# A change to a kernel

A Trainium2 kernel in Tile. Each change is traced through the code before it is run; then its result is given, and at the end why.

## The inputs

From the reference program:

~~~python
D_MODEL = 1024
BATCH = 1
SEQ = 512
DEPTH = 2
GRID_W = 64
CTX_LEN = 256
EPS = 1e-6
FOURIER_HEADS = 4
FOURIER_HEAD_DIM = D_MODEL // 8
FOURIER_WIDTH = FOURIER_HEADS * FOURIER_HEAD_DIM
HEAD_DIM = 64
N_Q_HEADS = (D_MODEL // 2) // HEAD_DIM
N_KV_HEADS = 2
GQA_GROUP = N_Q_HEADS // N_KV_HEADS
ATTN_WIDTH = N_Q_HEADS * HEAD_DIM
KV_WIDTH = N_KV_HEADS * HEAD_DIM
Q_END = FOURIER_WIDTH + ATTN_WIDTH
IN_WIDTH = Q_END + 2 * KV_WIDTH
MIX_WIDTH = FOURIER_WIDTH + ATTN_WIDTH
WINDOW = 128
BLOCK = 128
ROPE_THETA = 10000.0
POOL_WINDOWS = (2, 4, 8, 16)
POOL_GROUP = D_MODEL // len(POOL_WINDOWS)
FFN_HIDDEN = ((-(-8 * D_MODEL // 3)) + 255) // 256 * 256
N_EVEN = (DEPTH + 1) // 2
N_ODD = DEPTH // 2
kernel_name = "hybrid_fourier_window_pool_dit"
_drawn_inputs = setup_inputs
def setup_inputs(seed: int = 0) -> dict:
    key = jax.random.key(seed)
    ks = jax.random.split(key, 18)
    f32 = jnp.float32
    def nrm(k, shape, s=1.0):
        return s * jax.random.normal(k, shape, f32)
    return {
        'x': nrm(ks[0], (BATCH, SEQ, D_MODEL)),
        'c': nrm(ks[1], (BATCH, D_MODEL)),
        'ctx': nrm(ks[2], (BATCH, CTX_LEN, D_MODEL)),
        'c_ctx': nrm(ks[3], (D_MODEL,)),
        'ada_w': nrm(ks[4], (DEPTH, D_MODEL, 6 * D_MODEL), 0.5 * D_MODEL ** -0.5),
        'ada_b': nrm(ks[5], (DEPTH, 6 * D_MODEL), 0.02),
        'norm_mix_g': 1.0 + nrm(ks[6], (DEPTH, D_MODEL), 0.05),
        'norm_ffn_g': 1.0 + nrm(ks[7], (DEPTH, D_MODEL), 0.05),
        'mix_in_w': nrm(ks[8], (N_EVEN, D_MODEL, IN_WIDTH), D_MODEL ** -0.5),
        'mix_out_w': nrm(ks[9], (N_EVEN, MIX_WIDTH, D_MODEL), MIX_WIDTH ** -0.5),
        'attn_sink': nrm(ks[10], (N_EVEN, N_Q_HEADS), 0.5),
        'pool_w': nrm(ks[11], (N_ODD, len(POOL_WINDOWS), POOL_GROUP, POOL_GROUP), POOL_GROUP ** -0.5),
        'pool_scale': 1.0 + nrm(ks[12], (N_ODD, D_MODEL), 0.1),
        'ffn_w1': nrm(ks[13], (DEPTH, D_MODEL, FFN_HIDDEN), D_MODEL ** -0.5),
        'ffn_w3': nrm(ks[14], (DEPTH, D_MODEL, FFN_HIDDEN), D_MODEL ** -0.5),
        'ffn_w2': nrm(ks[15], (DEPTH, FFN_HIDDEN, D_MODEL), FFN_HIDDEN ** -0.5),
        'final_g': 1.0 + nrm(ks[16], (D_MODEL,), 0.05),
    }
def setup_inputs(seed=0):
    import zlib
    import numpy as np
    out = dict(_drawn_inputs(seed))
    spreads = {}
    factors = {'ctx': 3.798, 'norm_mix_g': 3.625, 'norm_ffn_g': 2.669, 'attn_sink': 8.0}
    for name, (base, spread) in spreads.items():
        noise = np.random.default_rng([zlib.crc32(name.encode()), seed]).standard_normal(out[name].shape)
        drawn = base * np.exp(spread * noise) if base else spread * noise
        out[name] = __import__('jax').numpy.asarray(drawn.astype(out[name].dtype))
    for name, factor in factors.items():
        out[name] = (out[name] * factor).astype(out[name].dtype)
    return out
~~~

## The kernel

This version passes the check below. Parts that the changes do not touch are left out, as marked.

~~~python
from contextlib import ExitStack
import concourse.bass as bass
import concourse.tile as tile
from concourse import mybir
from concourse.masks import make_identity
from concourse._compat import with_exitstack
F32 = mybir.dt.float32
F32R = mybir.dt.float32r
BF16 = mybir.dt.bfloat16
AF = mybir.ActivationFunctionType
ALU = mybir.AluOpType
AX = mybir.AxisListType
PSUM = bass.MemoryType.PSUM
P = 128
T = 512
L = 256
KT = 8
D = 1024
NHID = 22
GROUPS = [(0, 8), (8, 8), (16, 6)]
QUARTERED = (frozenset(range(6, NHID)), frozenset(range(4, NHID)))
NA = 16
EPS = 1e-6
WINS = (2, 4, 8, 16)
NEG = -1e38
@with_exitstack
def kernel_body(
    ctx: ExitStack,
# ... lines 29 to 50 left out
):
    nc = tc.nc
    cp = ctx.enter_context(tc.tile_pool(name="cp", bufs=1))
    wp_ = ctx.enter_context(tc.tile_pool(name="wp", bufs=3))
    pb = ctx.enter_context(tc.tile_pool(name="pb", bufs=2))
    mm = ctx.enter_context(tc.tile_pool(name="mm", bufs=3, space=PSUM))
    fl = ctx.enter_context(tc.tile_pool(name="fl", bufs=1, space=PSUM))
    wide = ExitStack()
    ss = wide.enter_context(tc.tile_pool(name="ss", bufs=2, space=PSUM))
    def act(out, in_, func=AF.Copy, **kw):
        return nc.scalar.activation(out=out, in_=in_, func=func, **kw)
    DVE, ACT, PE = mybir.EngineType.DVE, mybir.EngineType.Activation, mybir.EngineType.PE
    def last(engine):
        return next(q for q in reversed(nc.cur_bb.bb.instructions) if q.engine == engine)
    def pinned(engine, f, *a):
        with tc.issue_after(last(engine)):
            f(*a)
    def f32(ap):
        return ap.bitcast(F32)
    def big(name):
        return pb.tile([P, 4, T], F32R, tag="b8", bufs=4, name=name)
    def pick(pool, tag):
        return pb if tag == "tmp" else pool
    cond_sb = cp.tile([P, KT, 2], F32, name="cond_sb")
    nc.sync.dma_start(out=cond_sb, in_=cond)
    h = cp.tile([P, KT, T], F32, name="h")
    for i, j in ((0, 2), (2, 4), (4, 6), (6, 8)):
        nc.sync.dma_start(out=h[:, i:j, :], in_=xT[:, i:j, :])
    adaB_sb = cp.tile([P, 2, 48], F32, name="adaB_sb")
    g_sb = cp.tile([P, 6, KT], F32, name="g_sb")
    sink_sb = cp.tile([P, 8], F32, name="sink_sb")
    ones = cp.tile([P, P], F32, name="ones")
    nc.vector.memset(ones, 1.0)
    eps = cp.tile([P, 1], F32, name="eps")
    nc.vector.memset(eps, EPS)
    ident = cp.tile([P, P], F32, name="ident")
    make_identity(nc, ident)
    identb = cp.tile([P, P], BF16, name="identb")
    nc.vector.tensor_copy(identb, ident)
    mask_f = wp_.tile([P, 2, P], F32, tag="whi", bufs=3, name="mask_f")
# ... lines 91 to 95 left out
    mask = cp.tile([P, 2, P], BF16, name="mask")
    nc.vector.tensor_copy(mask, mask_f)
    nsink = cp.tile([P, 8], F32, name="nsink")
    condB = cp.tile([P, D], F32, name="condB")
    def raw_tile(n, name):
        return wp_.tile([P, n], F32, tag="raw", bufs=4, name=name)
    alt = {"pool": None}
    class Stream:
        def __init__(self, units, LD=4, LS=2):
            self.units, self.LD, self.LS, self.raw, self.ready, self.used = units, LD, LS, [], [], 0
            self.whole, self.slots = {i for i, u in enumerate(units) if len(u) > 2}, 0
        def load(self, n):
            while len(self.raw) < min(n, len(self.units)):
                src, m = self.units[len(self.raw)][:2]
                self.raw.append(raw_tile(m, "w_r"))
                nc.sync.dma_start(out=self.raw[-1], in_=src)
        def fill(self, used):
            while len(self.ready) < min(used + self.LS, len(self.units)):
                k = len(self.ready)
                if k in self.whole:
                    break
                self.load(k + 1)
                self.ready.append(self.split(self.raw[k]))
            self.load(used + self.LD)
        def split(self, src):
            n = src.shape[-1]
            hi, lo = self.slots_for(n)
            act(hi, src)
            nc.vector.tensor_tensor(lo, src, f32(hi), op=ALU.subtract)
            return hi, lo
        def slots_for(self, n):
            pool, t = (wp_, "") if alt["pool"] is None or self.slots % 2 == 0 else (alt["pool"], "2")
            self.slots += 1
            return [pool.tile([P, n], F32R, tag=w + t, bufs=3, name=m) for w, m in (("whi", "w_h"), ("wlo", "w_l"))]
        def take(self, n):
            k = len(self.ready)
            self.load(k + n)
            self.ready += [None] * n
            return self.raw[k:k + n]
        def skip(self, n):
            self.used += n
            self.load(self.used + self.LD)
        def get(self):
            self.used += 1
            self.fill(self.used)
            return self.ready[self.used - 1]
        def peek(self, n):
            self.load(self.used + n + 1)
            return self.raw[self.used + n]
    def passes(acc, w, m, start, stop, shared=False):
        (wh, wl), (mh, ml) = w, m
        nc.tensor.matmul(acc, wh, mh, start=start, stop=False, skip_group_check=shared)
        nc.tensor.matmul(acc, wl, mh, start=False, stop=False, skip_group_check=shared)
        nc.tensor.matmul(acc, wh, ml, start=False, stop=stop, skip_group_check=shared)
    def ada_load(src, alloc):
        units = []
        for u in range(4):
            units.append(alloc())
            nc.sync.dma_start(out=units[-1], in_=src[:, 2 * u:2 * u + 2, :].rearrange("p k c -> p (k c)"))
        return units
    def ada_cols(rows, ps2, nt, ncond):
        for t in range(nt):
            nc.tensor.transpose(ps2[:, t * P:(t + 1) * P], rows[:, t * P:(t + 1) * P], ident)
        red = cp.tile([P, nt, ncond], F32, tag=f"adared{nt}", bufs=2, name="red")
        v = ps2.rearrange("p (t g c) -> p t c g", t=nt, g=4, c=32)[:, :, 0:ncond, :]
        nc.vector.tensor_reduce(out=red, in_=v, op=ALU.add, axis=AX.X)
        return red
    ada = [cp.tile([P, 48], F32, name=f"ada{l}") for l in range(2)]
    class AdaCols:
        def __init__(self, blocks):
            self.tasks = [(l, t) for l, t0 in blocks for t in range(t0, t0 + 8)]
            self.raw, self.done, self.alone = [], 0, False
        def load(self, n):
            while len(self.raw) < min(n, len(self.tasks)):
                l, t = self.tasks[len(self.raw)]
                self.raw.append(pf.tile([P, 1024], F32, tag="adar", bufs=1, name="ada_r") if self.alone
                                else raw_tile(1024, "ada_r"))
                nc.sync.dma_start(out=self.raw[-1], in_=adaR[48 * l + t])
        def step(self, ahead=1):
            if self.done == len(self.tasks):
                return
            self.load(self.done + 1)
            (l, t), r = self.tasks[self.done], self.raw[self.done]
            nc.vector.scalar_tensor_tensor(out=r, in0=r, scalar=1.0, in1=condB, op0=ALU.mult, op1=ALU.mult,
                                           accum_out=ada[l][:, t:t + 1])
            self.done += 1
            if t % 8 == 7:
                c = slice(t - 7, t + 1)
                nc.vector.tensor_tensor(ada[l][:, c], ada[l][:, c], adaB_sb[:, l, c], op=ALU.add)
            self.load(self.done + ahead)
    class Norm:
        def __init__(self, pool, n, warm_at=1, sq=("tmp", 8, "tmp", 8), eng=None, direct=1, pool_at=()):
            self.pool_at = pool_at
            self.pool, self.n, self.warm_at, self.sq, self.eng = pool, n, warm_at, sq, eng
            self.nacc, self.parts = KT - direct, []
        def add(self, kt, src):
            sq, n = self.sq, self.n
            tag, bufs = sq[:2] if kt else sq[2:]
            s = pick(self.pool, tag).tile([P, n], F32, tag=tag, bufs=bufs, name="sq")
            if kt in self.pool_at:
                nc.gpsimd.tensor_tensor(s, src, src, op=ALU.mult)
            else:
                act(s, src, AF.Square)
            if kt == self.warm_at:
                warm = cp.tile([P, 1], F32, tag="warm", bufs=2, name="warm")
                act(warm, s[:, 0:1], AF.Sqrt)
            if kt == 0 or kt >= self.nacc:
                self.parts.append(s)
            else:
                (self.eng or nc.vector).tensor_tensor(self.parts[0], self.parts[0], s, op=ALU.add)
        def rstd_cols(self, ps=None):
            if ps is None:
                ps = mm.tile([P, 512], F32, tag="mm", name="nrm_ps")
            nb = self.n // P
            for m, src_ in enumerate(self.parts):
                for b in range(nb):
                    nc.tensor.matmul(ps[:, b:b + 1], src_[:, b * P:(b + 1) * P], ones[:, 0:1],
                                     start=(m == 0 and b == 0), stop=(m == len(self.parts) - 1 and b == nb - 1))
            std = cp.tile([P, nb], F32, tag="stdc", bufs=2, name="std")
            act(std, ps[:, 0:nb], AF.Sqrt, scale=1.0 / D, bias=eps)
            rs = cp.tile([P, nb], F32, tag="stdc", bufs=2, name="rs")
            nc.vector.reciprocal(out=rs, in_=std)
            return rs
        def rstd_short(self):
            rs = self.rstd_cols()
            bc = mm.tile([P, 512], F32, tag="mm", name="bc_ps")
            for b in range(self.n // P):
                nc.tensor.matmul(bc[:, b * P:(b + 1) * P], rs[:, b:b + 1].broadcast_to([P, P]), ident, start=True,
                                 stop=True)
            return bc
        def rstd(self, evac=False, banks=None):
            n, nb = self.n, self.n // P
            R = 32 * nb
            ps = banks[0] if banks else mm.tile([P, 512], F32, tag="mm", name="nrm_ps")
            for m, src_ in enumerate(self.parts):
                for b in range(nb):
                    nc.tensor.matmul(ps[32 * b:32 * b + 32, 0:P], ones[:, 0:32], src_[:, b * P:(b + 1) * P],
                                     start=(m == 0), stop=(m == len(self.parts) - 1), tile_position=(0, 32 * b))
            self.summed = last(PE)
            std = cp.tile([P, P], F32, tag="std", bufs=2, name="std")
            act(std[:R], ps[:R, 0:P], AF.Sqrt, scale=1.0 / D, bias=eps[:R])
            rs = cp.tile([P, P], F32, tag="std", bufs=2, name="rs")
            nc.vector.reciprocal(out=rs[:R], in_=std[:R])
            bc = banks[1] if banks else mm.tile([P, 512], F32, tag="mm", name="bc_ps")
# ... lines 240 to 244 left out
            rstd = self.pool.tile([P, n], F32, tag="Uh" if n == T else "gr", bufs=1, name="rstd")
            act(rstd, bc[:, :n])
            return rstd
    class Lead:
        def __init__(self, l, A, alloc, wb):
            self.l, self.A, self.alloc, self.hs = l, A, alloc, []
            self.wb = [wb[:, 0:P], wb[:, P:2 * P]]
        def shift(self, m, raw):
            for k in range(KT):
                b, r = ada[self.l][:, 24 + k:25 + k], raw[:, k * P:(k + 1) * P]
                if k == 0:
                    nc.vector.tensor_scalar_mul(self.wb[m], r, b)
                else:
                    nc.vector.scalar_tensor_tensor(out=self.wb[m], in0=r, scalar=b, in1=self.wb[m], op0=ALU.mult,
                                                   op1=ALU.add)
        def add(self, kt):
            hi, lo = self.alloc(kt, 0), self.alloc(kt, 1)
            scaled(h[:, kt, :], self.A[:, kt:kt + 1], hi, lo)
            self.hs.append((hi, lo))
        def product(self):
# ... lines 265 to 267 left out
            self.hp = ss.tile([P, 1024], F32, tag="s", name="h_ps")
# ... lines 269 to 273 left out
            ps = mm.tile([P, 512], F32, tag="mm", name="sh_ps")
            for m in range(2):
                nc.tensor.matmul(ps[:, m:m + 1], self.wb[m], ones[:, 0:1], start=True, stop=True)
            b = cp.tile([P, 2], F32, tag="lb", bufs=1, name="lb")
            act(b, ps[:, 0:2])
            self.b = b
        def result(self, rstd, sf):
            rb = sf("rb")
            act(rb, rstd)
            z1 = sf("z1")
            nc.vector.tensor_tensor(z1, self.hp[:, 0:512], rb, op=ALU.mult)
            si = sf("si")
            act(si, z1, AF.Silu, bias=self.b[:, 0:1])
            z3 = sf("z3")
            nc.vector.tensor_tensor(z3, self.hp[:, 512:1024], rb, op=ALU.mult)
            av = sf("av")
            nc.vector.scalar_tensor_tensor(out=av, in0=z3, scalar=self.b[:, 1:2], in1=si, op0=ALU.add, op1=ALU.mult)
            return av
    def scaled(h_, a, hi, lo):
        act(hi, h_, scale=a)
        nc.vector.scalar_tensor_tensor(out=lo, in0=h_, scalar=a, in1=f32(hi), op0=ALU.mult, op1=ALU.subtract)
    def norm_apply(pool, src, n, rstd, A, B, hi, lo, late=None, u=None):
        if u is None:
            u = pb.tile([P, n], F32, tag="tmp", bufs=8, name="nrm_u")
        nc.vector.scalar_tensor_tensor(out=u, in0=src, scalar=A, in1=rstd, op0=ALU.mult, op1=ALU.mult)
        act(hi, u, AF.Identity, bias=B)
        if late:
            late()
        def low():
            nc.vector.scalar_tensor_tensor(out=lo, in0=u, scalar=B, in1=f32(hi), op0=ALU.add, op1=ALU.subtract)
        if late is None:
            low()
        return low
    def scale_cols(l, t0, gi, name):
        a = cp.tile([P, KT], F32, name=name)
        nc.vector.scalar_tensor_tensor(out=a, in0=ada[l][:, t0:t0 + KT], scalar=1.0, in1=g_sb[:, gi, :],
                                       op0=ALU.add, op1=ALU.mult)
        return a
    def ffn_units(l):
        u = []
        for gi, (j0, nj) in enumerate(GROUPS):
            for j in range(j0, j0 + nj):
                whole = (True,) if j in QUARTERED[l] else ()
                u += [(w1[l, j], 1024) + whole, (w3[l, j], 1024) + whole]
            u += [(w2a[l, gi, dt] if gi < 2 else w2b[l, dt], nj * P) for dt in range(KT)]
        return u
    def wo_unit(dt, half):
        return wo[dt][:, half * 512:half * 512 + 512], 512
    ws = Stream([(wf[i], 1024) for i in range(4)] + [wo_unit(dt, half) for half in range(2) for dt in range(KT)]
                + ffn_units(0) + [(wp[0], 1024), (wp[1], 1024)] + ffn_units(1))
    with ExitStack() as es:
        pa = es.enter_context(tc.tile_pool(name="pa", bufs=1))
        pt = es.enter_context(tc.tile_pool(name="pt", bufs=2))
        def sl(name, n=512, dt=F32, tag="tmp", bufs=8):
            return pick(pt, tag).tile([P, n], dt, tag=tag, bufs=bufs, name=name)
        condS = sl("condS", n=256, tag="gr", bufs=1).rearrange("p (k c) -> p k c", k=KT)
        nc.vector.memset(condS, 0.0)
        act(condS[:, :, 0:2], cond_sb, AF.Silu)
        warm = cp.tile([P, 1], F32, tag="warm", bufs=2, name="warm")
        act(warm, condS[:, 0, 0:1], AF.Sqrt, scale=0.0)
        nx = Norm(pt, T, warm_at=None, direct=3, pool_at=(1, 4))
        for k in range(KT):
            nx.add(k, h[:, k, :])
        xn = []
        s1 = ss.tile([P, 1024], F32, tag="s", name="s_kv")
        s2 = ss.tile([P, 1024], F32, tag="s", name="s_cx")
# ... lines 340 to 342 left out
        XH, XL = [[big(n) for _ in range(2)] for n in ("XH", "XL")]
        perm_sb = pa.tile([P, P], F32, name="perm_sb")
# ... lines 345 to 347 left out
        def unit():
            nu[0] += 1
            return raw_tile(512, "ada_q") if nu[0] % 3 == 0 else sl("ada_q", tag="q", bufs=8)
        adau = []
        def ada_rows(units, ps, n):
            for u, r in enumerate(units):
                for k in range(2):
                    kt = 2 * u + k
                    g = kt % 4
                    nc.tensor.matmul(ps[32 * g:32 * g + 32, :], condS[:, kt, :], r[:, k * n:(k + 1) * n],
                                     start=(kt < 4), stop=(kt >= 4), tile_position=(0, 32 * g))
        def mod_rows(kt):
            ada_rows(adau[kt], misc[:, 0:256], 256)
            rows = sl("rows", n=256)
            act(rows, misc[:, 0:256])
            return rows
        def mod_cols(kt, rows):
            red = ada_cols(rows, misc[:, 256:512], 2, 2)
            m = cp.tile([P, 2, 2], F32, name=f"mcol{kt}")
            b = adaB_sb[:, 0, kt:kt + 9:8]
            nc.vector.tensor_tensor(m, red, b.unsqueeze(2).broadcast_to([P, 2, 2]), op=ALU.add)
            a = cp.tile([P, 2], F32, name=f"acol{kt}")
            nc.vector.tensor_scalar(a, m[:, 1, :], 1.0, g_sb[:, 0, kt:kt + 1], op0=ALU.add, op1=ALU.mult)
            mcols.append((a, m))
        wkv = []
        war = []
        def load_kt(kt):
            raw = sl("wa_r", n=774, tag="d3", bufs=8)[:, 0:768]
            adau.append(ada_load(adaP[kt], unit))
            if kt == 0:
                nc.sync.dma_start(out=adaB_sb, in_=adaB)
                nc.sync.dma_start(out=g_sb, in_=gains)
            nc.sync.dma_start(out=raw, in_=wa[kt])
            war.append(raw)
        wsp = []
        def split_w(kt):
            raw = war[kt]
            wh = wp_.tile([P, 512], F32R, tag="whi", bufs=3, name="wa_h")
            act(wh, raw[:, 0:512])
            wl = wp_.tile([P, 512], F32R, tag="wlo", bufs=3, name="wa_l")
            nc.vector.tensor_tensor(wl, raw[:, 0:512], f32(wh), op=ALU.subtract)
            if kt % 2 == 0:
                wkv.append([sl("wkv", n=640, dt=F32R, tag="p", bufs=10) for _ in range(2)])
            kh, kl = [t[:, (kt % 2) * 256:(kt % 2) * 256 + 256] for t in wkv[-1]]
            act(kh, raw[:, 512:768])
            nc.vector.tensor_tensor(kl, raw[:, 512:768], f32(kh), op=ALU.subtract)
            wsp.append((wh, wl, kh, kl))
        def prep_x(kt):
            a, m = mcols[kt]
            xh, xl = XH[kt // 4][:, kt % 4, :], XL[kt // 4][:, kt % 4, :]
            norm_apply(pt, h[:, kt, :], T, rstd_x, a[:, 0:1], m[:, 0, 0:1], xh, xl)
            xn.append((xh, xl))
        def project_x(kt, tiles):
            wh, wl, kh, kl = wsp[kt]
            for j in tiles:
                if j < 2:
                    w = (kh[:, j * P:(j + 1) * P], kl[:, j * P:(j + 1) * P])
                else:
                    w = (wh[:, (j - 2) * P:(j - 1) * P], wl[:, (j - 2) * P:(j - 1) * P])
                passes(accs[j], w, xn[kt], kt == 0, kt == KT - 1)
        cn = []
        def prep_ctx(kt):
            a, m = mcols[kt]
            c = sl("cn", dt=F32R, tag="gf"[kt % 2], bufs=(2, 4)[kt % 2])
            ch, cl = c[:, 0:L], c[:, L:2 * L]
            norm_apply(pt, ctx_v[kt], L, rstd_c, a[:, 1:2], m[:, 0, 1:2], ch, cl)
            cn.append((ch, cl))
        def project_ctx(kt):
            for j in range(2):
                c0 = (kt % 2) * 256 + j * P
                w = [t[:, c0:c0 + P] for t in wkv[kt // 2]]
                passes(s2[:, j * L:(j + 1) * L], w, cn[kt], kt == 0 and j == 0, kt == KT - 1 and j == 1)
        dh, dl = [], []
        def dft_constants():
            for c0, n in ((0, 772), (772, 774)):
                dr = raw_tile(n, "dft_r")
                nc.sync.dma_start(out=dr, in_=dft[:, c0:c0 + n])
                a = sl("dh", n=774, dt=F32R, tag="d3", bufs=8)
                act(a[:, :n], dr)
                b = sl("dl", n=774, dt=F32R, tag="d3", bufs=8)
                nc.vector.tensor_tensor(b[:, :n], dr, f32(a[:, :n]), op=ALU.subtract)
                dh.append(a)
                dl.append(b)
        acol = AdaCols([(0, 16), (0, 24), (0, 32)])
        for kt in range(3):
            load_kt(kt)
        r0 = last(ACT)
        with tc.issue_after(nx.summed):
            rows = mod_rows(0)
        mod_cols(0, rows)
        a0 = last(DVE)
        prep_x(0)
        with tc.issue_after(a0), tc.issue_after(r0):
# ... lines 441 to 443 left out
        accs += [mm.tile([P, 512], F32, tag="mm", name=f"q_ps{j}") for j in range(3)]
        accs.append(fl.tile([P, 512], F32, tag="fl", name="q_ps3"))
        rows = mod_rows(1)
        for kt in range(KT):
# ... lines 448 to 466 left out
            if kt == 5:
                ncx = Norm(pt, L, sq=("g", 2, "f", 4))
                for k in range(KT):
                    ncx.add(k, ctx_v[k])
# ... lines 471 to 479 left out
        KH = [sl(f"KH{i}", n=774, dt=F32R, tag="d3", bufs=8) for i in range(2)]
        KL = [sl(f"KL{i}", n=774, dt=F32R, tag="d3", bufs=8) for i in range(2)]
        QS = [sl(f"QS{i}", dt=F32R, tag="q", bufs=8) for i in range(8)]
        VS = pa.tile([P, 6, 2, 64], F32, name="VS")
        def take(src, sw):
            r0 = sl("r_0", n=640, tag="p", bufs=10)[:, 0:512]
            act(r0, src)
            return r0, sw
        def swap(r0, sw):
            nc.tensor.matmul(sw, perm_sb, r0, start=True, stop=True)
            t1 = sl("r_t1")
            nc.gpsimd.tensor_tensor(t1, r0, Ct, op=ALU.mult)
            return t1, sw
        def rot(t1, sw):
            t2 = sl("r_t2")
            nc.vector.tensor_tensor(t2, sw, St, op=ALU.mult)
            r = sl("r_r")
            nc.vector.tensor_tensor(r, t1, t2, op=ALU.add)
            return r
        def split_k(src, c0, n):
            for kv in range(2):
                a, b = slice(64 * kv, 64 * kv + 64), slice(64 - 64 * kv, 128 - 64 * kv)
                act(KH[kv][a, c0:c0 + n], src[a, :])
                nc.vector.tensor_tensor(KL[kv][a, c0:c0 + n], src[a, :], f32(KH[kv][a, c0:c0 + n]), op=ALU.subtract)
                act(KH[kv][b, c0:c0 + n], src[a, :])
                act(KL[kv][b, c0:c0 + n], f32(KL[kv][a, c0:c0 + n]))
        def split_q(j, r):
            for kv in range(2):
                a, b = slice(64 * kv, 64 * kv + 64), slice(64 - 64 * kv, 128 - 64 * kv)
                q = QS[4 * kv + j]
                act(q[a, :], r[a, :])
                nc.vector.tensor_tensor(q[b, :], r[a, :], f32(q[a, :]), op=ALU.subtract)
        def values(c, v, vp):
            n = v.shape[-1] // P
            for b in range(n):
                nc.tensor.transpose(vp[:, b * P:(b + 1) * P], v[:, b * P:(b + 1) * P], ident)
            act(VS[:, c:c + n, :, :].rearrange("p b k d -> p (b k d)"), vp)
# ... lines 517 to 536 left out
        def dcon(t, c0, n, rows=P):
            return (dh[t][:rows, c0:c0 + n], dl[t][:rows, c0:c0 + n])
        CD, SD = dcon(0, 0, P), dcon(0, P, P)
        CE = [dcon(0, 256 + 258 * i, 258) for i in range(2)]
        SO = [dcon(1, 258 * i, 258) for i in range(2)]
        RW = dcon(1, 516, 258, rows=2)
        us = []
        def fourier_in(i):
            w = ws.get()
            fp = fl.tile([P, 512], F32, tag="fl", name="f_ps")
            for kt in range(KT):
                s_ = slice(kt * P, (kt + 1) * P)
                passes(fp, (w[0][:, s_], w[1][:, s_]), xn[kt], kt == 0, kt == KT - 1)
                if kt == KT - 1:
                    us.append(sl("f_sb", tag="f", bufs=4))
                    act(us[-1], fp)
                yield
        def fourier_dft(i):
            f = us[i]
            U = sl("U", n=514, tag="ft", bufs=4)
# ... lines 557 to 565 left out
            gp = fl.tile([P, 512], F32, tag="fl", name="g_ps")
# ... lines 567 to 574 left out
            ep = fl.tile([P, 512], F32, tag="fl", name="e_ps")
# ... lines 576 to 587 left out
            op = fl.tile([P, 512], F32, tag="fl", name="o_ps")
# ... lines 589 to 597 left out
        def blocks(i):
            return [b for b in (i - 1, i, i + 1) if 0 <= b < 4]
        def scores(i, jp, s_, st):
# ... lines 601 to 606 left out
            sp = ss.tile([P, 1024], F32, tag="s", name="s_ps")
# ... lines 608 to 623 left out
        def recip(jp, nm, sm):
            d4 = sl("d4", n=4, tag="d4", bufs=2)
            nc.vector.tensor_tensor(d4.rearrange("p (k j) -> p k j", k=2), nm.rearrange("p (k j) -> p k j", k=2),
                                    sink_sb.rearrange("p (k j) -> p k j", k=2)[:, :, 2 * jp:2 * jp + 2], op=ALU.add)
            e4 = sl("e4", n=4, tag="e4", bufs=2)
            act(e4, d4, AF.Exp)
            s4 = sl("s4", n=4, tag="s4", bufs=2)
            nc.vector.tensor_tensor(s4, sm, e4, op=ALU.add)
            r4 = sl("r4", n=4, tag="r4", bufs=4)
            nc.vector.reciprocal(out=r4, in_=s4)
            return r4
        def attn_out(i, jp, st):
            kbs = blocks(i) + [4, 5]
            N = len(kbs)
            nm, sm, Ps = st
            def turn(n):
                tp = mm.tile([P, 512], F32, tag="mm", name="t_ps")
                for c in range(4):
                    nc.tensor.transpose(tp[:, c * P:(c + 1) * P], Ps[c][:, n * P:(n + 1) * P], ident)
                th = sl("th")
                act(th, tp)
                return th
            ops = mm.tile([P, 512], F32, tag="mm", name="pv_ps")
# ... lines 647 to 672 left out
        def mix_part(dt, half, mh, ml):
            w = ws.get()
            acc = (fl if half == 0 else mm).tile([P, 512], F32, tag="fl" if half == 0 else "mm", name="mo_ps")
            for k in range(4):
                s_ = slice(k * P, (k + 1) * P)
                passes(acc, (w[0][:, s_], w[1][:, s_]), (mh[:, k, :], ml[:, k, :]), k == 0, k == 3)
                if k == 3:
                    nc.vector.scalar_tensor_tensor(out=h[:, dt, :], in0=acc, scalar=ada[0][:, 16 + dt:17 + dt],
                                                   in1=h[:, dt, :], op0=ALU.mult, op1=ALU.add)
                yield
        def inputs():
            for n in range(4):
                yield from fourier_in(n)
        def dfts():
            for n in range(4):
                yield from fourier_dft(n)
        def mixes():
            for dt in range(KT):
                yield from mix_part(dt, 0, YH, YL)
        f_in, f_dft, f_mix = inputs(), dfts(), mixes()
        def run(gen, n):
            for _ in range(n):
                next(gen, None)
        def stats():
            return sl("nm", n=4, tag="nm", bufs=4), sl("sm", n=4, tag="sm", bufs=4), [None] * 4
        run(f_in, 4)
        kc = s2[:, 0:256]
# ... lines 700 to 705 left out
        vp = ss.tile([P, 1024], F32, tag="s", name="v_ps")
# ... lines 707 to 711 left out
        for s_ in range(4):
# ... lines 713 to 715 left out
                split_q(1, rot(*q1))
            if s_ == 1:
                q3 = swap(q3[0], mm.tile([P, 512], F32, tag="mm", name="sw_ps"))
            if s_ > 1:
                split_q(s_, rot(*(q2, q3)[s_ - 2]))
            run(f_in, 3)
        ADA, DFT, MIX = (2, 2, 2, 2, 4, 4, 4, 4), (0, 5, 5, 6, 0, 0, 0, 0), (0, 0, 0, 0, 9, 9, 8, 6)
        def fill(u, n, N):
            def due(c):
                return c[u] * (n + 1) // N - c[u] * n // N
            if u == 0:
                run(f_in, 2)
            run(f_dft, due(DFT))
            run(f_mix, due(MIX))
            for _ in range(due(ADA)):
                pinned(DVE, acol.step)
        for u, (i, jp) in enumerate(units):
            out = attn_out(i, jp, st)
            if u < 7:
                st = stats()
            for n in range(len(blocks(i)) + 2):
                if u < 7 and n < 4:
                    scores(*units[u + 1], n, st)
                next(out)
                fill(u, n, len(blocks(i)) + 2)
            if u == 0:
                run(f_in, 32)
                YH, YL, OH, OL = [big(n) for n in ("YH", "YL", "OH", "OL")]
            for _ in out:
                pass
        run(f_mix, 32)
        while acol.done < len(acol.tasks):
            acol.step()
        nrm = Norm(pt, T, eng=nc.gpsimd, direct=2)
        Af = scale_cols(0, 32, 2, "Af0")
        lead = Lead(0, Af, lambda kt, m: sl("hA", n=(512, 640)[m], dt=F32R, tag="qp"[m], bufs=(8, 10)[m])[:, 0:512],
                    sl("wb", tag="g", bufs=2))
        for dt in range(KT):
            for _ in mix_part(dt, 1, OH, OL):
                pass
            nrm.add(dt, h[:, dt, :])
            lead.add(dt)
        rstd = nrm.rstd()
        lead.product()
    pf = ctx.enter_context(tc.tile_pool(name="pf", bufs=2))
    stage = ExitStack()
    pq = bh = bl = None
    alt["pool"] = pf
    def sf(name, n=512, dt=F32, tag="tmp", bufs=8):
        return pick(pf, tag).tile([P, n], dt, tag=tag, bufs=bufs, name=name)
    acol1 = AdaCols([(0, 40)] + [(1, 8 * k) for k in range(6)])
    class Quarters:
        def __init__(self, pool, l, hn, us):
            self.pool, self.hn, self.us = pool, hn, us
            self.B = ada[l][:, 24:32]
            self.dB = cp.tile([P, 4], F32, name="dB")
            nc.vector.tensor_tensor(self.dB, self.B[:, 4:8], self.B[:, 0:4], op=ALU.subtract)
            self.t, self.f, self.ahead, self.work = {}, {}, [], []
        def pieces(self):
            for n in (3, 1, 2, 4):
                f = self.f[n] = self.pool.tile([P, 4, 256], F32, tag="s", bufs=2, name="t_f")
                for k in range(4):
                    ua, ub, o = self.us[k], self.us[k + 4], f[:, k, :]
                    if n == 1:
                        nc.vector.tensor_tensor(o, ua[:, 256:512], ua[:, 0:256], op=ALU.subtract)
                    else:
                        src = ub[:, 0:256] if n == 4 else ub[:, 256:512]
                        other = ua[:, 256:512] if n == 3 else self.f[n // 2][:, k, :]
                        sc = self.dB[:, k:k + 1] if n == 3 else self.B[:, 4 + k:5 + k]
                        nc.vector.scalar_tensor_tensor(out=o, in0=src, scalar=sc, in1=other, op0=ALU.add,
                                                       op1=ALU.subtract)
                hi = self.pool.tile([P, 4, 256], F32R, tag="t", bufs=8, name="t_h")
                act(hi, f)
                lo = self.pool.tile([P, 4, 256], F32R, tag="t", bufs=8, name="t_l")
# ... lines 790 to 792 left out
        def low(self, hi, lo, src, dram):
            act(hi, src)
            act(lo, f32(hi), scale=-1.0)
            nc.gpsimd.dma_start(out=lo, in_=dram, accum_op=ALU.add)
            return hi, lo
        def prepare(self):
            d1, d3 = [u[0] for u in ws.units[len(ws.ready):len(ws.ready) + 2]]
            r1, r3 = ws.take(2)
            n = dict(a1=self.low(*ws.slots_for(1024), r1, d1))
            self.ahead.append(n)
            yield
            s12 = self.pool.tile([P, 1024], F32, tag="s", bufs=2, name="s_f")
# ... lines 805 to 808 left out
            s34 = self.pool.tile([P, 1024], F32, tag="s", bufs=2, name="s_f")
            nc.vector.tensor_tensor(s34[:, 0:512], r1[:, 0:512], r3[:, 0:512], op=ALU.subtract)
            nc.vector.tensor_tensor(s34[:, 512:1024], r1[:, 512:1024], s12[:, 512:1024], op=ALU.subtract)
            hi, lo = [self.pool.tile([P, 512], F32R, tag="a22" + t, bufs=2, name="w_" + t) for t in "hl"]
            n["a22"] = self.low(hi, lo, r3[:, 512:1024], d3[:, 512:1024])
            n["s34"] = ws.split(s34)
            yield
        def step(self, i):
            if i == 0:
                self.work.append(self.prepare())
            next(self.work[0])
            if i == 2:
                self.work.pop(0)
        def moving(self, n, k):
            if n[0] == "t":
                return [x[:, k, :] for x in self.t[int(n[1])]]
            kt, c = k + (4 if n[1] == "2" else 0), slice(0, 256) if n[2] == "1" else slice(256, 512)
            return [x[:, c] for x in self.hn[kt]]
        def product(self, acc, w, c0, m, start=False):
            for k in range(4):
                s_ = slice(c0 + k * P, c0 + k * P + P)
                passes(acc, [x[:, s_] for x in w], self.moving(m, k), start and k == 0, k == 3, True)
        def run(self, left):
            w = self.ahead.pop(0)
            ws.skip(2)
            r = [self.ps.tile([P, 256], F32, tag=f"q{q}", bufs=1, name="h_ps") for q in range(4)]
            x, y, si, c = sf("x"), sf("y"), sf("si"), sf("c_q")
            q0, q1 = slice(0, 256), slice(256, 512)
            self.product(r[0], w["a1"], 0, "b11", start=True)
            act(x[:, q0], r[0])
            if left > 0:
                self.step(1)
            else:
                ws.fill(ws.used)
            self.product(r[2], w["s12"], 0, "t1", start=True)
            self.product(r[1], w["s12"], 512, "t2", start=True)
            nc.vector.tensor_tensor(x[:, q1], x[:, q0], r[1], op=ALU.add)
            nc.vector.tensor_tensor(y[:, q0], x[:, q1], r[2], op=ALU.add)
            self.product(r[0], w["a1"], 512, "b21")
            act(si[:, q0], r[0], AF.Silu)
            self.product(r[3], w["s34"], 0, "t3", start=True)
            nc.vector.tensor_tensor(c[:, q1], y[:, q0], r[3], op=ALU.add)
            if left > 0:
                self.step(2)
            if left > 1:
                self.step(0)
            self.product(r[2], w["s34"], 512, "b22")
            nc.vector.tensor_tensor(y[:, q1], x[:, q1], r[2], op=ALU.add)
            act(si[:, q1], y[:, q1], AF.Silu)
            self.product(r[3], w["a22"], 0, "t4")
            nc.vector.tensor_tensor(c[:, q0], x[:, q1], r[3], op=ALU.add)
            av = sf("av")
            nc.vector.tensor_tensor(av, si, c, op=ALU.mult)
            return av
    def ffn(l, rstd, A, lead, each=None, then=None):
        nonlocal ss
        phase = ExitStack()
        pool = phase.enter_context(tc.tile_pool(name="pt8", bufs=1, reuse_waits="tile"))
        nrm = Norm(pf, T)
        hn, late, us = [], [], []
        quartered = sorted(QUARTERED[l])
        for kt in range(KT):
            if kt % 4 == 0:
                HH, HL = big("hnh"), big("hnl")
            hh, hl = HH[:, kt % 4, :], HL[:, kt % 4, :]
            us.append(sf("nrm_u", tag="a", bufs=NA) if quartered else None)
            late.append(norm_apply(pf, h[:, kt, :], T, rstd, A[:, kt:kt + 1], ada[l][:, 24 + kt:25 + kt], hh, hl,
                                   late[-1] if late else (lambda: None), us[-1]))
            hn.append((hh, hl))
        late[-1]()
        if quartered:
            quarters = Quarters(pool, l, hn, us)
            pieces = quarters.pieces()
        order, narrow = ExitStack(), ExitStack()
        if quartered:
            order.enter_context(tc.manual_schedule(engines={PE}))
        for gi, (j0, nj) in enumerate(GROUPS):
            a = []
            for j in range(j0, j0 + nj):
                if j == 0:
                    av = lead.result(rstd, sf)
                elif j in quartered:
                    if j == quartered[0]:
                        wide.close()
                        quarters.ps = narrow.enter_context(tc.tile_pool(name="sq", bufs=1, space=PSUM,
                                                                        reuse_waits="tile"))
                    av = quarters.run(j0 + nj - 1 - j)
                else:
                    wA, wB = ws.get(), ws.get()
                    hp = ss.tile([P, 1024], F32, tag="s", name="h_ps")
                    for kt in range(KT):
                        s_ = slice(kt * P, (kt + 1) * P)
                        for m, w in enumerate((wA, wB)):
                            passes(hp[:, m * 512:(m + 1) * 512], (w[0][:, s_], w[1][:, s_]), hn[kt], kt == 0,
                                   kt == KT - 1)
                    si = sf("si")
                    act(si, hp[:, 0:512], AF.Silu)
                    av = sf("av")
                    nc.vector.tensor_tensor(av, si, hp[:, 512:1024], op=ALU.mult)
                ah, al = sf("ah", dt=F32R, tag="a", bufs=NA), sf("al", dt=F32R, tag="a", bufs=NA)
                act(ah, av)
                nc.vector.tensor_tensor(al, av, f32(ah), op=ALU.subtract)
                a.append((ah, al))
                if quartered and j < quartered[0]:
                    for _ in range((0, 1, 2, 1, 0, 0)[j]):
                        next(pieces)
                    if j + 1 == quartered[0]:
                        for i in (0, 1, 2, 0):
                            quarters.step(i)
                if l == 0 and j > 0:
                    acol1.alone = j + 1 >= quartered[0]
                    for _ in range(2 if 2 < j < quartered[0] else 1):
                        acol1.step()
            if gi == len(GROUPS) - 1:
                phase.close()
                if then:
                    then()
            for dt in range(KT):
                wh, wl = ws.get()
                if j0 + nj in quartered and dt >= KT - 3:
                    for i in ((0,), (1,), (2, 0))[dt - KT + 3]:
                        quarters.step(i)
                acc = mm.tile([P, 512], F32, tag="mm", name="w2_ps")
                for j in range(nj):
                    s_ = slice(j * P, (j + 1) * P)
                    passes(acc, (wh[:, s_], wl[:, s_]), a[j], j == 0, j == nj - 1)
                nc.vector.scalar_tensor_tensor(out=h[:, dt, :], in0=acc, scalar=ada[l][:, 40 + dt:41 + dt],
                                               in1=h[:, dt, :], op0=ALU.mult, op1=ALU.add)
                if l == 0 and gi < 2:
                    for n in range(2):
                        acol1.alone = n == 1 or dt == KT - 1
                        acol1.step()
                if gi == len(GROUPS) - 1:
                    nrm.add(dt, h[:, dt, :])
                    if each:
                        each(dt)
        order.close()
        if quartered:
            narrow.close()
            ss = wide.enter_context(tc.tile_pool(name="ss", bufs=2, space=PSUM, reuse_waits="tile"))
        return nrm
    xs, A1, PX = [], [], []
    def pool_stage():
        nonlocal pq, bh, bl
        pq = stage.enter_context(tc.tile_pool(name="pq", bufs=1, reuse_waits="tile"))
        bh = pq.tile([P, 4, 536], F32R, tag="bh", bufs=1, name="bh")
        bl = pq.tile([P, 4, 40], F32R, tag="bl", bufs=1, name="bl")
    def pool_band_load(g):
        br = raw_tile(536, "band_r")
        nc.sync.dma_start(out=br, in_=band[:, 536 * g:536 * g + 536])
        act(bh[:, g, :], br)
        for c, o in ((0, 0), (8, 384)):
            nc.vector.tensor_tensor(bl[:, g, c:c + 8], br[:, o:o + 8], f32(bh[:, g, o:o + 8]), op=ALU.subtract)
    pw, shift = [], []
    def pool_shift(u):
        raw = ws.peek(2)
        w = sf("wsh")
        for q in range(2):
            s_ = w[:, q * 256:q * 256 + 256]
            for k in range(2):
                kt = 4 * u + 2 * q + k
                b, r = ada[1][:, kt:kt + 1], raw[:, q * 512 + k * 256:q * 512 + k * 256 + 256]
                if k == 0:
                    nc.vector.tensor_scalar_mul(s_, r, b)
                else:
                    nc.vector.scalar_tensor_tensor(out=s_, in0=r, scalar=b, in1=s_, op0=ALU.mult, op1=ALU.add)
        shift.append(w)
    def pool_in(kt):
        if kt == 0:
            A1.append(scale_cols(1, 8, 1, "Am1"))
        if kt % 4 == 0:
            PX.append((big("pxh"), big("pxl")))
        xs.append([t[:, kt % 4, :] for t in PX[-1]])
        scaled(h[:, kt, :], A1[0][:, kt:kt + 1], *xs[-1])
        if kt < 4:
            pool_band_load(kt)
        if kt in (5, 6):
            pool_shift(kt - 5)
    nrm = ffn(0, rstd, Af, lead, pool_in, pool_stage)
    rs_c = nrm.rstd_cols()
    G1 = cp.tile([P, KT], F32, name="G1")
    nc.vector.tensor_tensor(G1, ada[1][:, 16:24], g_sb[:, 5, :], op=ALU.mult)
    nrm = Norm(pq, T, sq=("sq", 4, "sqa", 1), eng=nc.gpsimd, direct=4)
    spans = ((0, 0, 256, 0, 0, 0), (3, 256, 512, 136, 504, 8), (1, 120, 264, 392, 0, 0), (2, 248, 392, 392, 0, 0))
    def pool_z(g):
# ... lines 994 to 996 left out
        zp = ss.tile([P, 1024], F32, tag="s", name="z_ps")
        zs = []
        for half in range(2):
# ... lines 1000 to 1006 left out
            zh, zl = [pq.tile([P, 512], F32R, tag="z", bufs=10, name=n) for n in ("zh", "zl")]
            z = sf("z")
            for b in range(2 * half, 2 * half + 2):
                c = slice((b % 2) * 256, (b % 2) * 256 + 256)
# ... lines 1011 to 1017 left out
    def pool_band(g, zs):
        for t in range(2):
            dt = 2 * g + t
            acc = mm.tile([P, 512], F32, tag="mm", name="pl_ps")
# ... lines 1022 to 1034 left out
    for u in range(2):
        ps = mm.tile([P, 512], F32, tag="mm", name="wsh_ps")
        nc.tensor.matmul(ps, ones, shift[u], start=True, stop=True)
        shift[u] = pq.tile([P, 512], F32, tag="shift", bufs=2, name="shift")
# ... lines 1039 to 1058 left out
    def kt_major(a):
        return c_(a.reshape(-1, P, a.shape[-1]).transpose(1, 0, 2))
    def unit(a):
        k, m = a.shape
        return c_(a.reshape(k // P, P, m // P, P).transpose(2, 1, 0, 3)).reshape(m // P, P, k)
    def cols(a):
        return c_(a.reshape(-1, P).T)
# ... lines 1066 to 1121 left out
def kernel(**inputs):
# ... lines 1123 to 1130 left out
    for name, a in host.items():
        arrays[f"in_{name}_dram"] = a
        args.append(nc.dram_tensor(f"in_{name}_dram", a.shape, _mybir.dt.from_np(a.dtype), kind="ExternalInput").ap())
    args.append(nc.dram_tensor("out_0_dram", (KT, P, T), _mybir.dt.from_np(_np.dtype("float32")),
# ... lines 1135 to 1141 left out
~~~

## The check

Each version is built for the chip and then run in the instruction-level simulator with its race detector on. The run must end, and the outputs must be finite and agree with the reference within bounds. A version can fail by a data race, a semaphore race, a deadlock, NaN or inf, wrong values, a read of memory that it has not written, or a refusal by the build. The simulator fills memory that was never written with NaN and refuses most reads of bytes that still belong to an earlier tile. Tile gives a tile its slot at its first write; tiles of one tag take their slots in the order in which the code first writes them, while other ready work may be reordered; a deadlock over slots is found when the kernel is built.

## Change 1, to the kernel above

~~~diff
--- before.py
+++ after.py
@@ -19,6 +19,7 @@
 NHID = 22
 GROUPS = [(0, 8), (8, 8), (16, 6)]
 QUARTERED = (frozenset(range(6, NHID)), frozenset(range(4, NHID)))
+COLUMNS = ((2, 3, 4, 5, 9, 11, 13, 17, 19), (1, 2, 3, 4, 5, 6, 7, 9))
 NA = 16
 EPS = 1e-6
 WINS = (2, 4, 8, 16)
@@ -69,8 +70,6 @@
         return ap.bitcast(F32)
     def big(name):
         return pb.tile([P, 4, T], F32R, tag="b8", bufs=4, name=name)
-    def pick(pool, tag):
-        return pb if tag == "tmp" else pool
     cond_sb = cp.tile([P, KT, 2], F32, name="cond_sb")
     nc.sync.dma_start(out=cond_sb, in_=cond)
     h = cp.tile([P, KT, T], F32, name="h")
@@ -123,10 +122,6 @@
             act(hi, src)
             nc.vector.tensor_tensor(lo, src, f32(hi), op=ALU.subtract)
             return hi, lo
-        def slots_for(self, n):
-            pool, t = (wp_, "") if alt["pool"] is None or self.slots % 2 == 0 else (alt["pool"], "2")
-            self.slots += 1
-            return [pool.tile([P, n], F32R, tag=w + t, bufs=3, name=m) for w, m in (("whi", "w_h"), ("wlo", "w_l"))]
         def take(self, n):
             k = len(self.ready)
             self.load(k + n)
@@ -142,6 +137,10 @@
         def peek(self, n):
             self.load(self.used + n + 1)
             return self.raw[self.used + n]
+        def slots_for(self, n):
+            pool, t = (wp_, "") if alt["pool"] is None or self.slots % 2 == 0 else (alt["pool"], "2")
+            self.slots += 1
+            return [pool.tile([P, n], F32R, tag=w + t, bufs=3, name=m) for w, m in (("whi", "w_h"), ("wlo", "w_l"))]
     def passes(acc, w, m, start, stop, shared=False):
         (wh, wl), (mh, ml) = w, m
         nc.tensor.matmul(acc, wh, mh, start=start, stop=False, skip_group_check=shared)
@@ -164,14 +163,13 @@
     class AdaCols:
         def __init__(self, blocks):
             self.tasks = [(l, t) for l, t0 in blocks for t in range(t0, t0 + 8)]
-            self.raw, self.done, self.alone = [], 0, False
+            self.raw, self.done, self.ahead, self.room = [], 0, 1, [lambda: raw_tile(1024, "ada_r")]
         def load(self, n):
             while len(self.raw) < min(n, len(self.tasks)):
                 l, t = self.tasks[len(self.raw)]
-                self.raw.append(pf.tile([P, 1024], F32, tag="adar", bufs=1, name="ada_r") if self.alone
-                                else raw_tile(1024, "ada_r"))
+                self.raw.append(self.room[len(self.raw) % len(self.room)]())
                 nc.sync.dma_start(out=self.raw[-1], in_=adaR[48 * l + t])
-        def step(self, ahead=1):
+        def step(self):
             if self.done == len(self.tasks):
                 return
             self.load(self.done + 1)
@@ -182,7 +180,7 @@
             if t % 8 == 7:
                 c = slice(t - 7, t + 1)
                 nc.vector.tensor_tensor(ada[l][:, c], ada[l][:, c], adaB_sb[:, l, c], op=ALU.add)
-            self.load(self.done + ahead)
+            self.load(self.done + self.ahead)
     class Norm:
         def __init__(self, pool, n, warm_at=1, sq=("tmp", 8, "tmp", 8), eng=None, direct=1, pool_at=()):
             self.pool_at = pool_at
@@ -191,7 +189,7 @@
         def add(self, kt, src):
             sq, n = self.sq, self.n
             tag, bufs = sq[:2] if kt else sq[2:]
-            s = pick(self.pool, tag).tile([P, n], F32, tag=tag, bufs=bufs, name="sq")
+            s = self.pool.tile([P, n], F32, tag=tag, bufs=bufs, name="sq")
             if kt in self.pool_at:
                 nc.gpsimd.tensor_tensor(s, src, src, op=ALU.mult)
             else:
@@ -294,7 +292,7 @@
         nc.vector.scalar_tensor_tensor(out=lo, in0=h_, scalar=a, in1=f32(hi), op0=ALU.mult, op1=ALU.subtract)
     def norm_apply(pool, src, n, rstd, A, B, hi, lo, late=None, u=None):
         if u is None:
-            u = pb.tile([P, n], F32, tag="tmp", bufs=8, name="nrm_u")
+            u = pool.tile([P, n], F32, tag="tmp", bufs=8, name="nrm_u")
         nc.vector.scalar_tensor_tensor(out=u, in0=src, scalar=A, in1=rstd, op0=ALU.mult, op1=ALU.mult)
         act(hi, u, AF.Identity, bias=B)
         if late:
@@ -325,7 +323,7 @@
         pa = es.enter_context(tc.tile_pool(name="pa", bufs=1))
         pt = es.enter_context(tc.tile_pool(name="pt", bufs=2))
         def sl(name, n=512, dt=F32, tag="tmp", bufs=8):
-            return pick(pt, tag).tile([P, n], dt, tag=tag, bufs=bufs, name=name)
+            return pt.tile([P, n], dt, tag=tag, bufs=bufs, name=name)
         condS = sl("condS", n=256, tag="gr", bufs=1).rearrange("p (k c) -> p k c", k=KT)
         nc.vector.memset(condS, 0.0)
         act(condS[:, :, 0:2], cond_sb, AF.Silu)
@@ -428,7 +426,7 @@
                 nc.vector.tensor_tensor(b[:, :n], dr, f32(a[:, :n]), op=ALU.subtract)
                 dh.append(a)
                 dl.append(b)
-        acol = AdaCols([(0, 16), (0, 24), (0, 32)])
+        acol = AdaCols([(0, 8 * k) for k in range(2, 6)])
         for kt in range(3):
             load_kt(kt)
         r0 = last(ACT)
@@ -719,7 +717,7 @@
             if s_ > 1:
                 split_q(s_, rot(*(q2, q3)[s_ - 2]))
             run(f_in, 3)
-        ADA, DFT, MIX = (2, 2, 2, 2, 4, 4, 4, 4), (0, 5, 5, 6, 0, 0, 0, 0), (0, 0, 0, 0, 9, 9, 8, 6)
+        ADA, DFT, MIX = (3, 5, 5, 5, 4, 4, 3, 3), (0, 5, 5, 6, 0, 0, 0, 0), (0, 0, 0, 0, 9, 9, 8, 6)
         def fill(u, n, N):
             def due(c):
                 return c[u] * (n + 1) // N - c[u] * n // N
@@ -761,9 +759,12 @@
     stage = ExitStack()
     pq = bh = bl = None
     alt["pool"] = pf
-    def sf(name, n=512, dt=F32, tag="tmp", bufs=8):
-        return pick(pf, tag).tile([P, n], dt, tag=tag, bufs=bufs, name=name)
-    acol1 = AdaCols([(0, 40)] + [(1, 8 * k) for k in range(6)])
+    def sf(name, n=512, dt=F32, tag="tmp", bufs=6):
+        return pf.tile([P, n], dt, tag=tag, bufs=bufs, name=name)
+    def ada_home():
+        return pf.tile([P, 1024], F32, tag="adar", bufs=2, name="ada_r")
+    acol1 = AdaCols([(1, 8 * k) for k in range(6)])
+    acol1.room, acol1.ahead = [ada_home], 2
     class Quarters:
         def __init__(self, pool, l, hn, us):
             self.pool, self.hn, self.us = pool, hn, us
@@ -864,7 +865,7 @@
         nonlocal ss
         phase = ExitStack()
         pool = phase.enter_context(tc.tile_pool(name="pt8", bufs=1, reuse_waits="tile"))
-        nrm = Norm(pf, T)
+        nrm = Norm(pf, T, sq=("tmp", 6, "tmp", 6))
         hn, late, us = [], [], []
         quartered = sorted(QUARTERED[l])
         for kt in range(KT):
@@ -915,10 +916,8 @@
                     if j + 1 == quartered[0]:
                         for i in (0, 1, 2, 0):
                             quarters.step(i)
-                if l == 0 and j > 0:
-                    acol1.alone = j + 1 >= quartered[0]
-                    for _ in range(2 if 2 < j < quartered[0] else 1):
-                        acol1.step()
+                if j in COLUMNS[l]:
+                    pinned(DVE, acol1.step)
             if gi == len(GROUPS) - 1:
                 phase.close()
                 if then:
@@ -934,10 +933,12 @@
                     passes(acc, (wh[:, s_], wl[:, s_]), a[j], j == 0, j == nj - 1)
                 nc.vector.scalar_tensor_tensor(out=h[:, dt, :], in0=acc, scalar=ada[l][:, 40 + dt:41 + dt],
                                                in1=h[:, dt, :], op0=ALU.mult, op1=ALU.add)
-                if l == 0 and gi < 2:
-                    for n in range(2):
-                        acol1.alone = n == 1 or dt == KT - 1
-                        acol1.step()
+                if l == 0:
+                    early = gi < 2 and dt < KT - 3
+                    acol1.room = [ada_home] + early * [lambda: pool.tile([P, 1024], F32, tag="s", bufs=2, name="ada_r")]
+                    acol1.ahead = 2 + early
+                    for _ in range(2 if early else gi < 2 or dt < 5):
+                        pinned(DVE, acol1.step)
                 if gi == len(GROUPS) - 1:
                     nrm.add(dt, h[:, dt, :])
                     if each:
~~~

### Trace

**Step 1. The hunks, in order.**
- A `COLUMNS` table is added: nine `j` values for layer 0, eight for layer 1.
- `pick` goes. Tag `tmp` no longer lives in `pb`; it lives in `pt` (8 slots) and then in `pf` (6).
- `slots_for` moves within its class, text unchanged.
- `AdaCols`: `alone` becomes a `room` list indexed by `len(self.raw) % len(self.room)`, and `ahead` becomes a field.
- `Norm.add`, `norm_apply` and `sl` allocate `tmp` from their own pool.
- `acol` covers ada[0] columns 16..47 (was 16..39), and `ADA` is new.
- `sf` uses 6 slots. `ada_home` has tag `adar`, 2 slots. `acol1` covers ada[1] only, with ahead 2.
- `ffn`: `Norm` takes tmp 6, steps follow `COLUMNS[l]` and are pinned on DVE, and the w2 loop of layer 0 sets room and ahead and steps pinned.

**Step 2. Is space preserved?** In the second phase `tmp` was 8 × 2048 = 16384 B and `adar` 4096 B, together 20480 B. Now `tmp` is 6 × 2048 = 12288 B and `adar` 2 × 4096 = 8192 B, again 20480 B. In the first phase 16384 B moves from `pb` to `pt`. The total is unchanged in both phases.

**Step 3. Does `tmp` with 6 slots strand a writer?** `Quarters.run` takes x, y, si, c, av: five. `lead.result` takes rb, z1, si, z3, av: five. Their readers are all emitted before the sixth or seventh tile is first written. At the end of `ffn(0)`, the live ones are `parts[0]`, two `wsh`, the sq of kt 7 and one transient: five. `norm_apply` in `ffn` receives `us[-1]`, because both layers have quartered units, so its `bufs=8` default is not reached with `pf` there. No shortage in the printed lines.

**Step 4. Do acol's tasks finish before use?** `AdaCols([(0, 8 * k) for k in range(2, 6)])` gives 32 tasks. `ADA` sums to 3+5+5+5+4+4+3+3 = 32. `f_mix` starts at u = 4, after 18 tasks, so columns 16..23 with their bias (task 8) are ready. `while acol.done < len(acol.tasks)` drains before `scale_cols(0, 32, ...)`. Columns 40..47 of ada[0] are thus ready for the w2 of layer 0. Each step still holds one `raw` tile ahead, beside at most two unsplit ws tiles. Good.

**Step 5. Can the mixed rooms deadlock?** Group 0 steps at j = 2, 3, 4, 5, so done = 4 and raws 0..5 are in `adar`. At dt = 0 `early` is true and ahead is 3. After task 4, `load(8)` puts raw 6 in `adar` and raw 7 in the pool's tag `s`. Live `adar` tiles are 5 and 6, which is two. After dt = 4, done is 14, with raws 14 (home), 15 (pool) and 16 (home).

The question is whether `quarters.step` starves. At dt = 6, `s12` takes the slot of `s` beside raw 15, and task 15 then runs. At dt = 7, `s34` needs a slot other than that of `s12`, which it reads; raw 15 has been consumed by an earlier instruction. Raw 16 is in `adar`.

Group 1: done is 17 after group 0, plus j = 9, 11, 13 makes 20, and 30 after dt = 4. Raw 31 is the pool one and 32 the home one, the same parity. Group 2 has `early` false, so the room is `[ada_home]` and the closed pool is not touched. There is no slot cycle.

**Step 6. How many acol1 tasks are done at each reader?** There are 48 tasks, ada[1] columns 0..47. In `ffn(0)`:
- `COLUMNS[0]` gives 9.
- w2 of groups 0 and 1 gives 5 × 2 + 3 × 1 = 13 each, 26 together. `range(True)` is one trip.
- w2 of group 2 gives 5 (dt 0..4).

The total is 40. Before the change the count was 56 = 2 + 6 + 16 + 32 with 56 tasks, so that version needed no step elsewhere.

Readers inside and after `ffn(0)`: `pool_in(0)` reads columns 8..15, with 36 tasks done. `pool_shift` reads 0..7. `G1` reads 16..23 after 40. Columns 24..39 are complete for the norm and scale of layer 1. All these hold.

**Step 7. Columns 40..47 of layer 1.** Their reader is in w2: `scalar=ada[l][:, 40 + dt:41 + dt]`, reached first at group 0, after j = 0..7. `COLUMNS[1] = (1, 2, 3, 4, 5, 6, 7, 9)`.
- j = 0: no step.
- j = 1: task 40 writes column 40.
- j = 4: task 43 writes column 43.
- j = 7: task 46 writes column 46, done = 47.

Then the dt loop of group 0 begins. In it the step is under `if l == 0`, so nothing more is done. Task 47 comes at j = 9, in group 1.

**Step 8. What group 0 reads.** The bias add runs only under `if t % 8 == 7`, i.e. with t = 47. So dt = 0..6 multiply by columns that lack `adaB_sb`: finite but wrong gates for the first eight hidden blocks. dt = 7 reads `ada[1][:, 47:48]`. The only writer of that column is `accum_out=ada[l][:, t:t + 1]` of task 47, emitted later. `ada` is one tile per layer from `cp` with its own name, so no earlier tile wrote those bytes under any name.

Could scheduling rescue it? The read is traced before the write, so the tracker sees write-after-read and holds the write behind the read. The read meets bytes nothing wrote, on every schedule. They are filled with NaN.

Could an unprinted line complete the tasks? The call of `ffn(1, ...)` is in left-out lines. The old count of 56 left no work there and the diff adds none, and `COLUMNS[1]` itself provides eight more, so tasks 40..47 are meant for layer 1.

**Step 9. Remaining places.** `pinned` adds an edge to an already emitted DVE instruction, so it points backward only. The operands of the steps are SBUF fp32 as before, all starting at partition 0. The moved `slots_for` is called only after the class exists. Nothing there fails earlier.

**Step 10. Weighing.** The build should succeed, as space and slots close. Layer 0 and the pool stage should compute correctly. The missing bias at dt = 0..6 of layer 1, group 0, is finite and would surface only in the comparison. The read of the never-written column 47 at dt = 7 comes during the run and is certain. It should be reported as an unwritten read.

Verdict before the run: it reads memory that it has not written, or goes out of bounds (chance of passing: 4 in 100).

### Result

The version read memory that it had not written, or went out of bounds.

~~~text
RuntimeError: Attempt to read data for sbuf tensor ada1_107 (id: 20) accessed memory that's uninitialized
~~~

## Trying a fix

Steps 7 and 8 found this fault. The message's `ada1_107` is `ada[1]`; the read without a writer is column 47 at dt = 7. Id 20 adds nothing. Task 47 belongs before group 0's w2, and j = 0 is the free position there.

~~~diff
--- before.py
+++ after.py
@@ -20,5 +20,5 @@
 GROUPS = [(0, 8), (8, 8), (16, 6)]
 QUARTERED = (frozenset(range(6, NHID)), frozenset(range(4, NHID)))
-COLUMNS = ((2, 3, 4, 5, 9, 11, 13, 17, 19), (1, 2, 3, 4, 5, 6, 7, 9))
+COLUMNS = ((2, 3, 4, 5, 9, 11, 13, 17, 19), (0, 1, 2, 3, 4, 5, 6, 7))
 NA = 16
 EPS = 1e-6
~~~

Tasks 40..47 now run at j = 0..7, and the bias add follows task 47 before the w2 loop of group 0. The count stays 48. The step at j = 0 uses the two `adar` slots, already loaded by then, and takes no `tmp` slot; its pin points backward. The remaining risk is a fault in the rest of layer 1 that the stopped run never reached, which seems small. Chance of passing: 90 in 100.

The patched version passed the check.

The patched version passed, which confirms that `ffn(1)` lacked one task before group 0's w2; it was not run on a chip. The patch cures the fault: the eight tasks now end at j = 7, bias add included. It gives up no part of the change beyond moving one step from j = 9 to j = 0. An extra `j` in `COLUMNS[0]`, such as 16, would also supply the task by the count, but was not run.

## Why change 1 failed

The deciding rule is in the code and in the check: a gate column of layer 1 must be written by its `acol1` task, and completed by the bias add, before w2 reads it, and the simulator refuses w2's read of an unwritten column. The original kernel was protected because all 56 of its tasks ran within `ffn(0)`.

By the code a chip would be harmed too: column 47 would hold leftover bytes, and columns 40..46 would lack `adaB_sb`, which is added only when `t % 8 == 7` (not run).

The trace in hindsight. The forecast before the first run was right. Steps 7 and 8 decided it, with the counts of step 6. Step 8 is wrong to call `accum_out` the only writer of column 47: the bias add writes columns 40..47 too. It follows the accumulation in the same call of `step`, so it also comes after the read at dt = 7, and the conclusion stands.

The recount agrees: 32 `acol` tasks in step 4, 14 and 30 tasks after dt = 4 in step 5, 36 at `pool_in(0)` and 56 before the change in step 6.

Step 8's doubt about an unprinted line supplying the missing task is settled by the runs. Step 5's slot argument rested partly on the left-out lines of `prepare`; the simulator reached the read, so the build found no slot cycle.

To carry over. When a change spreads column tasks over hand-listed loop trips, sum the trips up to each reader and compare with the column it reads. Check also where the step that finishes a group, such as its bias add, falls against the group's first reader.
